# A change to a kernel

A Trainium2 kernel in raw Bass. Each change is traced through the code before it is run; then its result is given, and at the end why.

## The inputs

From the reference program:

~~~python
D_MODEL = 1024
BATCH = 1
SEQ = 1024
DEPTH = 1
MEM_LEN = 256
NORM_EPS = 1e-6
MLA_HEADS = 8
MLA_NOPE_DIM = 64
MLA_ROPE_DIM = 32
MLA_QK_DIM = MLA_NOPE_DIM + MLA_ROPE_DIM
MLA_V_DIM = 64
MLA_Q_RANK = 192
MLA_KV_RANK = 128
ROPE_BASE = 10000.0
Q_BLOCK = 128
HG_HEADS = 4
HG_KEY_DIM = 128
HG_VAL_DIM = 128
HG_CHUNK = 64
MLA_WIDTH = MLA_HEADS * MLA_V_DIM
HG_FWIDTH = HG_HEADS * HG_KEY_DIM
HG_WIDTH = HG_HEADS * HG_VAL_DIM
MIX_WIDTH = MLA_WIDTH + HG_WIDTH
IN_SIZES = (MLA_Q_RANK, MLA_KV_RANK, MLA_ROPE_DIM, HG_FWIDTH, HG_FWIDTH, HG_FWIDTH, HG_WIDTH, HG_WIDTH)
IN_WIDTH = sum(IN_SIZES)
X_HEADS = 4
X_HEAD_DIM = D_MODEL // X_HEADS
MOE_GROUPS = 8
MOE_PER_GROUP = 8
MOE_EXPERTS = MOE_GROUPS * MOE_PER_GROUP
MOE_TOP_K = 2
MOE_HIDDEN = 256
MOE_BLOCK = 128
_first_inputs = first_inputs
SSM_GROUP = 16
SSM_WIDTH = D_MODEL // 2
SSM_GROUPS = SSM_WIDTH // SSM_GROUP
SSM_STATE = 64
CONV_WIDTH = D_MODEL
CONV_K = 3
D_FF = 4 * D_MODEL
DT_MIN = 1e-3
DT_MAX = 1e-1
def setup_inputs(seed=0):
    out = dict(first_inputs(seed))
    for name, value in second_inputs(seed + 1).items():
        if name != "x":
            out[name + "_2"] = value
    return out
def setup_inputs(seed=0):
    import zlib
    import numpy as np
    out = dict(_drawn_inputs(seed))
    spreads = {}
    factors = {'norm_ffn': 8.0,
     'moe_w_group': 3.831,
     'moe_b_group': 8.0,
     'moe_w_expert': 4.103,
     'moe_b_expert': 8.0,
     'moe_w_gate': 3.809,
     'moe_w_up': 3.583,
     'moe_w_down': 3.585,
     'norm_mix_g_2': 59.373,
     'b_in_2': 59.419,
     'lam_re_2': 64.0,
     'lam_im_2': 64.0,
     'log_dt_2': 64.0,
     'ssm_b_re_2': 64.0,
     'ssm_b_im_2': 64.0,
     'ssm_c_re_2': 64.0,
     'ssm_c_im_2': 64.0,
     'ssm_d_2': 200.0,
     'w_glu_a_2': 3.276,
     'w_glu_b_2': 23.905,
     'conv_b_2': 200.0,
     'norm_mlp_g_2': 200.0,
     'norm_final_g_2': 22.885}
    for name, (base, spread) in spreads.items():
        noise = np.random.default_rng([zlib.crc32(name.encode()), seed]).standard_normal(out[name].shape)
        drawn = base * np.exp(spread * noise) if base else spread * noise
        out[name] = jnp.asarray(drawn.astype(out[name].dtype))
    for name, factor in factors.items():
        out[name] = (out[name] * factor).astype(out[name].dtype)
    return out
~~~

## The kernel

This version passes the check below. Parts that the changes do not touch are left out, as marked.

~~~python
import math
from contextlib import ExitStack
import numpy as np
import concourse.bass as bass
from concourse import mybir
P = 128
F32 = mybir.dt.float32
F32R = mybir.dt.float32r
BF16 = mybir.dt.bfloat16
I32 = mybir.dt.int32
ALU = mybir.AluOpType
ACT = mybir.ActivationFunctionType
AX = mybir.AxisListType.X
T = 1024
NT = T // P
D = 1024
KD = D // P
EPS = 1e-6
CH = 512
MH, NOPE, ROPE, VD = 8, 64, 32, 64
QK = NOPE + ROPE
QR, KVR = 192, 128
# ... lines 23 to 27 left out
MEM = 256
XH, XD = 4, 256
G, PG, E, EH = 8, 8, 64, 256
CAP = 64
PAIRED = E * CAP // P
OVB = 31
NBLK = PAIRED + OVB
SG, SC, SN = 32, 16, 64
# ... lines 36 to 45 left out
    def __init__(self, eng, sem, tally):
        self.eng, self.sem, self.tally = eng, sem, tally
# ... lines 48 to 52 left out
    def __init__(self, nc, ctx):
        self.nc, self.ctx, self.n, self.live, self.spent = nc, ctx, 0, [], []
        self.own = {}
        for e in ("vector", "scalar", "gpsimd", "tensor"):
            self.own[e] = (ctx.enter_context(nc.semaphore(f"{e}_step")), [0])
        self.arrived = [ctx.enter_context(nc.semaphore(f"weights{b}_arrived")) for b in range(2)]
        self.arrivals = [0, 0]
    def chain(self, name, eng):
        sem, tally = self.own[name]
        return Chain(eng, sem, tally)
    def sem(self, name):
        self.n += 1
        self.live.append(self.nc.alloc_semaphore(f"{name}_{self.n}"))
        return self.live[-1]
# ... lines 67 to 76 left out
def sbuf(ctx, nc, name, shape, dt=F32):
# ... lines 78 to 80 left out
    return tensor, nc.alloc_sbuf_tensor_at(other, shape, F32, offset=nc.sbuf_base - 4 * math.prod(shape[1:]))
# ... lines 82 to 85 left out
    rows = a["x"][0].rearrange("(m p) d -> p m d", p=P)
# ... lines 87 to 120 left out
def norm_transpose(c, name, src, dst, gain, tiles, keep=None):
# ... lines 122 to 129 left out
        squared, scale_ready, row_ready, turned, evacuated = [
            c.sem(f"{name}_{x}") for x in ("squared", "scale_ready", "row_ready", "turned", "evacuated")]
# ... lines 132 to 178 left out
def norm_split(c, name, src, dst, gain, tiles, room=None, loads=(), arrived=None, fetch=None,
               gain_in=None, ahead=None, first=None, stream=None, following=None, sums_of=None):
# ... lines 181 to 185 left out
    rows = lambda n: blocks[n][0][:, blocks[n][1]]
# ... lines 187 to 194 left out
        summed, rooted, inverted, row_ready, turned, high_ready, evacuated = [c.sem(f"{name}_{x}") for x in (
            "summed", "rooted", "inverted", "row_ready", "turned", "high_ready", "evacuated")]
# ... lines 197 to 299 left out
    def __init__(self, w, rows, src, evacuate, engine, tokens=None, then=None, finish=None, after=0,
                 ready=None):
        self.w, self.rows, self.evacuate, self.engine, self.then = w, rows, evacuate, engine, then
        self.src, self.nk, self.finish, self.after, self.ready = src, w.shape[1], finish, after, ready
        self.tokens = tokens or (lambda b: slice(b * P, (b + 1) * P))
class Stream:
    def __init__(self, c, ctx, name, kp=2, cuts=2):
        self.c, self.kp, self.cuts, self.started, self.precut = c, kp, cuts, 0, 0
        self.raw = sbuf(ctx, c.nc, f"{name}_raw", [P, 2, kp, CH])
        self.cut = sbuf(ctx, c.nc, f"{name}_cut", [P, cuts, 2, kp, CH])
# ... lines 310 to 314 left out
        for s, (_, _, w) in enumerate(self.pieces(jobs)[:2]):
# ... lines 316 to 320 left out
        raw, (high, _) = self.first_pieces(self.pieces(jobs)[0][2])
# ... lines 322 to 324 left out
        raw, (high, low) = self.first_pieces(self.pieces(jobs)[0][2])
# ... lines 326 to 331 left out
    n, started, before, precut = len(pieces), stream.started, list(c.arrivals), stream.precut
# ... lines 333 to 481 left out
        turned, high_ready, emptied = [c.sem(f"{name}_{x}") for x in ("turned", "high_ready", "emptied")]
# ... lines 483 to 508 left out
        turned = c.sem(f"{name}_turned")
# ... lines 510 to 547 left out
        scored, bias_ready, probs_ready, turned, mixed, stored = [
            c.sem(f"{name}_{x}") for x in
            ("scored", "bias_ready", "probs_ready", "turned", "mixed", "stored")]
# ... lines 551 to 650 left out
        scored, bias_ready, probs_ready, scaled, turned, mixed, stored = [
            c.sem(f"{name}_{x}") for x in
            ("scored", "bias_ready", "probs_ready", "scaled", "turned", "mixed", "stored")]
# ... lines 654 to 806 left out
def wide_norm(c, name, x, junk, ssq, width, gain, store=None):
# ... lines 808 to 847 left out
    do = c.chain("gpsimd", pool)
# ... lines 849 to 855 left out
        do(nc.gpsimd.affine_select(out=blocks(now), in_=blocks(c.ones[:]), compare_op=ALU.is_ge, fill=0.0,
                                   base=0, pattern=[[-w, P // w], [0, w]], channel_multiplier=1))
        do(nc.gpsimd.affine_select(out=blocks(now), in_=blocks(now), compare_op=ALU.is_ge, fill=0.0,
                                   base=w - 1, pattern=[[w, P // w], [0, w]], channel_multiplier=-1))
# ... lines 860 to 863 left out
    return bass.AP(tensor=a.tensor, offset=a.offset + offset, ap=[list(a.ap[0])] + [list(d) for d in dims])
# ... lines 865 to 871 left out
        whole, mine = lies("hg_whole", [P, 2, 2, T // 2], 48), lies("hg_mine", [P, 2, T], 56)
# ... lines 873 to 878 left out
        seeded, product, keys_grown, gathered, queries_grown, placed, corners = [per_slot(n) for n in (
            "seeded", "product", "keys_grown", "gathered", "queries_grown", "placed", "corners")]
        merged, turned, copied, update, stepped, summed, evacuated = [per_slot(n) for n in (
            "merged", "turned", "copied", "update", "stepped", "summed", "evacuated")]
        wide = lambda a, which: ps[:, 4 * a + 2 * which:4 * a + 2 * which + 2, :].rearrange(
            "p b (c t) -> p (b c) t", t=P)
# ... lines 885 to 1072 left out
    def __init__(self, c, mla_in, posi, cos, sin, kn, small, gains, room, bounds, keep, key):
        self.c, self.mla_in, self.posi, self.cos, self.sin, self.kn = c, mla_in, posi, cos, sin, kn
        self.rstd, self.under = small[:, 0:2], small[:, 2]
        self.gain, self.other = gains
        self.logits, self.lb, self.lb1 = bounds
        self.keep, self.key = keep, key
        half = NT * HALF
        take = lambda i: room[:, i * half:(i + 1) * half].rearrange("p (m d) -> p m d", d=HALF)
        self.ang, self.t, self.tables = take(0), take(1), [take(2 + i) for i in range(4)]
        self.pos = room[:, 6 * half:6 * half + NT]
        self.junk = room[:, 7 * half:7 * half + QR + KVR + ROPE]
        self.dve = self.act = None
        self.angle_ready, self.trig_ready, self.summed, self.rooted = [
            c.hold_sem(f"rope_{n}") for n in ("angle_ready", "trig_ready", "summed", "rooted")]
        self.apart, self.bounded = c.hold_sem("bounds_apart"), c.hold_sem("bounds_ready")
# ... lines 1088 to 1100 left out
        do = self.c.chain("scalar", act)
        parts = ((0, QR, self.rstd[:, 0]), (QR, KVR, self.rstd[:, 1]), (QR + KVR, ROPE, self.under))
# ... lines 1103 to 1138 left out
        do = self.c.chain("vector", dve)
# ... lines 1140 to 1172 left out
def mla_prepare(c, a, mla_in, side, qn, gains, onorm, values, gate, hT, scratch, qT, kT, v, rq):
# ... lines 1174 to 1176 left out
    at = [0]
# ... lines 1178 to 1193 left out
    with ExitStack() as ctx:
# ... lines 1195 to 1199 left out
        turned, w_in, q_made, kv_made, tables_made = [c.sem(f"prep_{n}") for n in (
            "turned", "weights_in", "q_made", "kv_made", "tables_made")]
# ... lines 1202 to 1218 left out
        with nc.Block() as block:
# ... lines 1220 to 1324 left out
            def _(dve):
                do = c.chain("vector", dve)
                wide = lambda t, n: t.unsqueeze(2).to_broadcast([P, MH, n])
                def take_low(m):
                    ps, sem = bank(("low", m), dve)
# ... lines 1330 to 1407 left out
def mix_first(c, a, x):
    nc = c.nc
    with ExitStack() as ctx:
# ... lines 1411 to 1422 left out
        with ExitStack() as hg:
# ... lines 1424 to 1448 left out
            low = lies("mix_low", [P, KD, T], 48)
# ... lines 1450 to 1455 left out
            with low_:
                stream = Stream(c, low_, "mix_w", kp=1, cuts=3)
                room = values[:].rearrange("p m v -> p (m v)")
# ... lines 1459 to 1505 left out
def add_jobs(c, src, w, x, back=None):
    nc = c.nc
    def add(i):
        at = slice(i * CH, (i + 1) * CH)
# ... lines 1510 to 1515 left out
class MemoryRows:
    TOP = 16 * 1024
    def __init__(self, c, a):
        nc = c.nc
        self.a, self.c = a, c
        at = nc.sbuf_top - self.TOP
        self.mem = nc.alloc_sbuf_tensor_at("x_mem", [P, MEM // P, D], F32, offset=at)
        self.gains = nc.alloc_sbuf_tensor_at("x_gains", [P, 2, D], F32, offset=at + 4 * D * MEM // P)
        self.probsT = nc.alloc_sbuf_tensor_at("x_probsT", [P, 2, MEM // P, CH], F32, offset=at)
        self.probs = nc.alloc_sbuf_tensor_at("x_probs", [P, 3, MEM], F32, offset=at + 8 * 1024)
        self.fetched = c.hold_sem("memory_fetched")
    def fetch(self, sp):
        a = self.a
        for t, src in ((self.mem[:], a["mem"][0].rearrange("(m p) d -> p m d", p=P)),
                       (self.gains[:, 0], a["norm_mem"].to_broadcast([P, D])),
                       (self.gains[:, 1], a["norm_cross"].to_broadcast([P, D]))):
            sp.dma_start(t, src).then_inc(self.fetched, 16)
class RowsNorm(Side):
    banks = 6
    def __init__(self, c, x, dst, gain, room, ssq, rstd):
        self.c, self.x, self.dst, self.gain, self.ssq, self.rstd = c, x, dst, gain, ssq, rstd
        self.junk, self.normed = room[:, 2 * D:3 * D], room[:, 0:2 * D].rearrange("p (b d) -> p b d", b=2)
        self.summed, self.rooted, self.inverted, self.row_ready, self.turned, self.high_ready, self.split = [
            c.hold_sem(f"x_rows_{n}") for n in (
                "summed", "rooted", "inverted", "row_ready", "turned", "high_ready", "split")]
# ... lines 1541 to 1580 left out
class KeyNorm(Side):
    def __init__(self, c, kv, q, ssq, q_ssq, squares, junk, gain, other):
        self.c, self.kv, self.q, self.ssq, self.q_ssq, self.gain, self.other = c, kv, q, ssq, q_ssq, gain, other
        self.squares, self.junk = squares, junk
        self.dve = self.act = None
        self.summed, self.rooted, self.q_summed = [c.hold_sem(f"x_k_{n}") for n in ("summed", "rooted", "q_summed")]
# ... lines 1587 to 1598 left out
        do = self.c.chain("vector", dve)
# ... lines 1600 to 1620 left out
        do = self.c.chain("scalar", act)
# ... lines 1622 to 1632 left out
def memory_attention(c, name, q, kv, kT, qT, gain, q_ssq, out, rows):
    nc = c.nc
    c.recycle(0)
    high, low = out
# ... lines 1637 to 1641 left out
    with ExitStack() as ctx:
# ... lines 1643 to 1648 left out
        scored, bias_ready, probs_ready, divided, turned, high_ready, stored = [c.sem(f"{name}_{x}") for x in (
            "scored", "bias_ready", "probs_ready", "divided", "turned", "high_ready", "stored")]
# ... lines 1651 to 1673 left out
        with nc.Block() as block:
            @block.tensor
            def _(pe):
                for k, (what, m, g) in enumerate(items):
                    if k >= 6:
                        pe.wait_ge(taken_in[k % 2], k // 2 - 2)
                    src = kv if what == "k" else q
# ... lines 1681 to 1758 left out
            def _(act):
                nc.scalar.activation(q_ssq, q_ssq, ACT.Sqrt, bias=c.eps[:, 0:1], scale=1.0 / XD).then_inc(rooted, 1)
                take_in(act, 0, lambda o, t: nc.scalar.activation(o, t, ACT.Copy))
                def exps(i):
# ... lines 1763 to 1783 left out
def cross_first(c, a, x):
    nc = c.nc
    kv_cols = 2 * XH * XD
    rows = c.memory
    with ExitStack() as ctx:
# ... lines 1789 to 1794 left out
        low = s("x_low", [P, KD, T])
        q = s("x_q", [P, NT, XH * XD])
        pair = (high, low)
        memT = [nc.alloc_sbuf_tensor_at(f"x_memT{i}", [P, KD, MEM], F32,
                                        offset=nc.sbuf_base - 4 * KD * MEM * (i + 1)) for i in range(2)]
# ... lines 1800 to 1807 left out
        small_in = c.hold_sem("x_gains_in")
        small = [(t[:], a[w][0].rearrange("(j p) -> p j", p=P)) for t, w in ((gain, "x_q_norm"), (other, "x_k_norm"))]
        room = q[:].rearrange("p m d -> p (m d)")[:, 0:3 * D]
        def fetch(sp):
            stream.begin(sp, kv_jobs)
            with nc.allow_non_contiguous_dma("small parameters"):
                for t, src in small:
                    sp.dma_start(t, src).then_inc(small_in, 16)
# ... lines 1816 to 1819 left out
        project(c, "x_kv_up", stream, kv_jobs, banks=MEM // P, following=q_jobs,
                side=RowsNorm(c, x, pair, rows.gains[:, 1], room, s("x_rows_ssq", [P, NT]), s("x_rows_rstd", [P, NT])))
        norms = KeyNorm(c, kv, q, ssq[:], q_ssq[:], kT[:].rearrange("p (a b) t -> p a (b t)", a=XH)[:, :, 0:XD],
                        rows.gains[:, :, 0:XD], gain[:], other[:])
# ... lines 1824 to 1836 stand in the diff
    down = 4 * 2 * (EH // P) * D
# ... lines 1838 to 1843 stand in the diff
    with ExitStack() as ctx:
        s = lambda n, shape, dt=F32: sbuf(ctx, nc, n, shape, dt)
        bias, lg = s("rt_bias", [P, 1, NE]), s("rt_logits", [P, NT, NE])
        loads = [(gain[:], a["norm_ffn"][0].rearrange("(p k) -> p k", p=P)),
                 (wr[:, :, 0:G], a["moe_w_group"][0].rearrange("(p k) n -> p k n", p=P)),
                 (wr[:, :, G:], a["moe_w_expert"][0].rearrange("(p k) n -> p k n", p=P)),
# ... lines 1850 to 1873 stand in the diff
        atblk = picks[:, 0:2 * NT * NBLK].rearrange("p (k m b) -> p k m b", k=2, b=NBLK)
        both, ones, before = s("rt_both", [P, NT, E], BF16), s("rt_ones", [P, P], BF16), s("rt_before", [P, P], BF16)
        nb, high = s("rt_nb", [P, 1, E]), s("rt_high", [P, 1, E])
        dest, blk, pos, val = [s(f"rt_{n}", [P, 2, NT]) for n in ("dest", "blk", "pos", "val")]
        free, rowv, tokv = s("rt_free", [P, NBLK]), s("rt_rowv", [P, NBLK]), s("rt_tokv", [P, NBLK])
        ps, ps_l, ps_b = psum(ctx, nc, "ffn_ps", 4), psum(ctx, nc, "ffn_logitsT_ps", 2), psum(ctx, nc, "ffn_logits_ps", 2)
        gain_loaded, loaded, summed, rooted, inverted, row_ready, turned, evacuated, made, taken, back, logits_ready = [
# ... lines 1881 to 1888 stand in the diff
            for b in range(BUF):
                eng.wait_ge(kept[b], 16 * len(range(b, NT, BUF)))
# ... lines 1891 to 1893 left out
        with nc.Block() as block:
            @block.sync
            def _(sp):
                with nc.allow_non_contiguous_dma("small parameters"):
                    for i, (t, src) in enumerate(loads):
                        sp.dma_start(t, src).then_inc(loaded if i else gain_loaded, 16)
                for n in range(2):
# ... lines 1901 to 1907 stand in the diff
                                                              allow_small_or_imprecise_dtypes=True).then_inc(indices, 1)
                it(ids8[:], [[0, NT], [1, 8]], 0, 0)
                it(tok[:], [[P, NT]], 0, 1)
                it(first_slot[:, 0], [[CAP, E]], 0, 0)
# ... lines 1912 to 1917 stand in the diff
                    if m >= BUF:
                        act.wait_ge(turned, m - BUF + 1)
                        act.wait_ge(kept[m % BUF], 16 * (m // BUF))
                    nc.scalar.activation(row(m), x[:, m], ACT.Square, accum_out=ssq[:, m:m + 1]).then_inc(summed, 1)
# ... lines 1922 to 1926 left out
                for m in range(NT):
                    act.wait_ge(row_ready, m + 1)
                    nc.scalar.dma_start(xn[m * P:(m + 1) * P, :], row(m)).then_inc(kept[m % BUF], 16)
# ... lines 1930 to 1934 left out
                for k, t in enumerate((ex, m2)):
                    act.wait_ge(exps, k + 1)
                    nc.scalar.activation(t[:], t[:], ACT.Exp).then_inc(exps_done, 1)
            @block.vector
            def _(dve):
# ... lines 1940 to 1962 left out
                v = nc.vector
                do(nc.vector.tensor_reduce(gm[:], lg[:, :, 0:G], AX, ALU.max))
# ... lines 1965 to 1982 stand in the diff
                                               oh[k][:].unsqueeze(2).to_broadcast([P, NT, G, PG]), ALU.mult))
                flat = [pick[k].rearrange("p m g l -> p m (g l)") for k in range(2)]
                nc.vector.tensor_tensor(both[:], flat[0], flat[1], ALU.add).then_inc(picked, 1)
                dve.wait_ge(exps_done, 2)
                do(v.tensor_reduce(gs[:], ex[:], AX, ALU.add))
                do(v.tensor_scalar(m1[:], m2[:], 1.0, None, ALU.add))
# ... lines 1989 to 1994 stand in the diff
                do(v.tensor_scalar(nb[:], nb[:], ROUND, None, ALU.add))
                do(v.tensor_scalar(nb[:], nb[:], -ROUND, None, ALU.add))
# ... lines 1997 to 2016 stand in the diff
                        v.tensor_scalar(atblk[:, k, m], idsb[:], blk[:, k, m:m + 1], val[:, k, m:m + 1],
# ... lines 2018 to 2030 stand in the diff
                def logits(m):
                    pe.wait_ge(evacuated, m + 1)
# ... lines 2033 to 2059 left out
                pe.wait_ge(indices, 6)
                pe.wait_ge(picked, 1)
# ... lines 2062 to 2067 left out
                ins.then_inc(ranked, 1)
                n = [(k, m) for k in range(2) for m in range(NT)]
                for i, (k, m) in enumerate(n):
                    pe.wait_ge(placed, i + 1)
                    ins = nc.tensor.matmul(ps_r[:, 2, :NBLK], atpos[:, k, m], atblk[:, k, m], start=(i == 0),
                                           stop=(i == len(n) - 1))
                ins.then_inc(filled, 1)
def wait_for(eng, sem, value):
    if not (isinstance(value, int) and value <= 0):
        eng.wait_ge(sem, value)
def expert_weights(c, ctx, name, small, parts, sem):
    return (sbuf(ctx, c.nc, f"{name}_wgu", [P, small * parts, 2, KD, EH]),
# ... lines 2080 to 2120 stand in the diff
        load_expert_weights(
            sp, self.a, (self.wgu, self.wd, self.gu_in, self.d_in), b % self.slots, self.parts, expert,
            (lambda: wait_for(sp, self.up_done, n - self.slots + 1),
# ... lines 2124 to 2141 stand in the diff
        self.nc.gpsimd.tensor_copy(self.irow[:, b:b + 1], source).then_inc(self.placed, 1)
        bound = pool.to_reg(2 * T - 1)
        pool.wait_ge(self.placed, n + 1)
        pool.wait_ge(self.res_ready, n + 1)
        pool.sem_inc(self.scatters, 1)
        self.nc.gpsimd.indirect_dma_start(
            out=self.y[:], out_offset=bass.IndirectOffsetOnAxis(ap=self.irow[:, b:b + 1], axis=0),
            in_=self.res[:, b % self.small], in_offset=None,
            bounds_check=bound, oob_is_err=False).then_inc(self.scattered[b], 16)
    def turn_rows(self, pe, n, b, use):
        pe.wait_ge(self.gathered[b], 16 * use + 16)
        wait_for(pe, self.rowsT_ready, n)
# ... lines 2154 to 2156 left out
        ins.then_inc(self.rows_turned, 1)
    def up(self, pe, n, b, use):
        pe.wait_ge(self.rowsT_ready, n + 1)
        w, i, each = b % self.slots, b % self.small, 32 * self.parts
        pe.wait_ge(self.gu_in[w], each * self.filled(b, use) + each)
# ... lines 2162 to 2167 left out
        ins.then_inc(self.up_done, 1)
# ... lines 2169 to 2175 left out
    def down(self, pe, n, b, use):
# ... lines 2177 to 2204 left out
    def gate(self, act, n, b):
        act.wait_ge(self.up_done, n + 1)
        wait_for(act, self.hid_ready, n - self.small + 1)
        self.nc.scalar.activation(self.gated[:, b % self.small], self.ps_h[:, b % self.small, :EH],
                                  ACT.Silu).then_inc(self.gated_ready, 1)
    def take_result(self, act, n, b, use):
        act.wait_ge(self.down_done, n + 1)
        earlier = b - self.small
        wait_for(act, self.scattered[earlier % self.depth], 16 * use + (16 if earlier >= 0 else 0))
        self.nc.scalar.activation(self.res[:, b % self.small].rearrange("p (h n) -> p h n", n=CH), self.ps_y[:],
                                  ACT.Copy).then_inc(self.res_ready, 1)
BUFS = 3
# ... lines 2217 to 2229 left out
def moe_first(c, a, x):
    nc = c.nc
    xn = nc.dram_tensor("ffn_rows", [T, D], F32).ap()
    y = c.results
    with ExitStack() as ctx:
        s = lambda n, shape, dt=F32: sbuf(ctx, nc, n, shape, dt)
        gain = s("ffn_gain", [P, KD])
        w1, w2 = c.shares
# ... lines 2238 to 2248 stand in the diff
                @block.sync
                def _(sp):
                    def body(n, b, use):
                        if not isinstance(n, int) or n >= 3:
                            st.load_weights(sp, n, b, n * 2)
                    over_blocks(sp, body)
                @block.gpsimd
# ... lines 2256 to 2264 stand in the diff
                        st.scatter(pool, n, b, n, use)
                    over_blocks(pool, body)
                    c.clear()
                    for b in range(BUFS):
                        pool.wait_ge(st.scattered[b], 16 * len(range(b, PAIRED, BUFS)))
                @block.tensor
                def _(pe):
# ... lines 2272 to 2274 left out
                    def body(n, b, use):
# ... lines 2276 to 2278 left out
                            st.up(pe, *nxt)
                        st.turn_hidden(pe, n, b)
                        st.down(pe, n, b, use)
# ... lines 2282 to 2289 stand in the diff
                        ids = ids_over[:, at]
                        n = ids.shape[-1]
                        do(nc.vector.tensor_tensor(over[:, :n], oend[:].to_broadcast([P, n, E]),
# ... lines 2293 to 2307 left out
                def _(act):
# ... lines 2309 to 2311 left out
                            st.gate(act, *nxt[:2])
                        st.take_result(act, n, b, use)
# ... lines 2314 to 2320 stand in the diff
                with eng.If(count > 0):
                    with eng.Fori(0, OVB) as j:
                        with eng.If(j < count):
                            body(j)
            with nc.Block() as block:
# ... lines 2326 to 2332 left out
                def _(pool):
                    def body(j):
# ... lines 2335 to 2337 left out
                        pool.sem_inc(blocks_out, 1)
# ... lines 2339 to 2360 left out
class ExpertSums:
    def __init__(self, c, x, places, residual, moved):
        self.c, self.nc, self.x, self.places, self.residual, self.moved = c, c.nc, x, places, residual, moved
        self.src = c.results.rearrange("(m p k) d -> p m k d", p=P, k=2)
        self.got = [c.sem(f"sum_rows{m}_in") for m in range(NT)]
        self.shared, self.first, self.added = [c.sem(f"sum_{n}") for n in ("shared", "first", "added")]
# ... lines 2367 to 2384 left out
    def scalar(self, act, m):
# ... lines 2386 to 2388 left out
        row = self.place(m)[:, 1]
# ... lines 2390 to 2440 left out
class Spaces:
    def __init__(self, c, a, relaid, u, first, second, third, small, first_free):
        nc = c.nc
        self.c, self.nc, self.a, self.relaid, self.u, self.first_free = c, nc, a, relaid, u, first_free
        Q = PAIRS
        wide = lambda t, n: t.rearrange("p (q n) -> p q n", n=n)
# ... lines 2447 to 2511 left out
class Convolution(Side):
    def __init__(self, c, convolve, source, high, low):
        self.c, self.convolve, self.source, self.high, self.low = c, convolve, source, high, low
        self.high_ready, self.low_ready = c.hold_sem("conv_high_ready"), c.hold_sem("conv_low_ready")
        self.dve = self.act = None
# ... lines 2517 to 2542 left out
class Split(Side):
    def __init__(self, c, src, pair, first):
        self.c, self.src, self.pair, self.first = c, src, pair, first
        self.high_ready, self.low_ready = [c.hold_sem(f"m2_split_{n}") for n in (
            "high_ready", "low_ready")]
# ... lines 2548 to 2559 left out
class Gelu(Side):
    banks = 4
    def __init__(self, c, y, z, high, low):
        self.c, self.y, self.z, self.high, self.low = c, y, z, high, low
        self.dve = self.act = self.pe = None
        self.gelu_ready, self.made, self.high_ready = [c.hold_sem(f"z_{n}") for n in ("gelu_ready", "made", "high_ready")]
        self.took = c.hold_sem("z_taken")
# ... lines 2567 to 2626 left out
class Parameters(Side):
    def __init__(self, spaces):
        self.x = spaces
        self.dve = self.act = None
# ... lines 2631 to 2650 left out
    def vector_steps(self, dve):
# ... lines 2652 to 2700 left out
        wide = lambda v: v.unsqueeze(2).to_broadcast([P, Q, SC])
# ... lines 2702 to 2735 left out
class Recurrence(Side):
# ... lines 2737 to 2739 left out
    def __init__(self, spaces, parameters):
        self.x, self.parameters = spaces, parameters
        self.dve = self.act = self.pe = self.sp = None
        self.spent = 0.0
    def when(self, n):
        first = n - n % 8
# ... lines 2746 to 2748 left out
    def vector(self, dve, s):
        if self.dve is None:
            self.dve = self.vector_steps(dve)
        over = s is None or self.piece_of_out(s)
# ... lines 2753 to 2997 left out
def mix_second(c, a, x):
# ... lines 2999 to 3002 left out
    with ExitStack() as ctx:
# ... lines 3004 to 3007 left out
        residual = nc.dram_tensor("residual", [P, NT * D], F32).ap()
# ... lines 3009 to 3143 left out
    def __init__(self, c, a, x, gain, junk, ssq, rstd):
        self.c, self.nc, self.a, self.x = c, c.nc, a, x
        self.gain, self.junk, self.ssq, self.rstd = gain, junk, ssq, rstd
        self.out = c.out[0].rearrange("(m p) d -> p m d", p=P)
        self.gain_in, self.summed, self.rooted, self.inverted, self.scaled = [c.sem(f"fin_{n}") for n in (
            "gain_in", "summed", "rooted", "inverted", "scaled")]
# ... lines 3150 to 3186 left out
def program(nc, a, out, stages=("mix", "cross", "moe", "mix2", "mlp")):
    with ExitStack() as ctx:
# ... lines 3189 to 3191 left out
        c.relaid = nc.dram_tensor("s5_laid_out", [P, S5_RAW + 8 * P + 9 * KD], F32).ap()
# ... lines 3193 to 3216 left out
~~~

## The check

Each version is built for the chip and then run in the instruction-level simulator with its race detector on. The run must end, and the outputs must be finite and agree with the reference within bounds. A version can fail by a data race, a semaphore race, a deadlock, NaN or inf, wrong values, a read of memory that it has not written, or a refusal by the build. The simulator fills memory that was never written with NaN and refuses most reads of bytes that still belong to an earlier tile.

## Change 1, to the kernel above

~~~diff
--- before.py
+++ after.py
@@ -1824,13 +1824,13 @@
         project(c, "x_q_up", stream, q_jobs, side=norms, following=out_jobs)
         memory_attention(c, "x_attn", q, kv, kT, hT, gain, q_ssq[:], pair, rows)
         project(c, "x_out", stream, out_jobs)
-def pick_first(nc, do, v, mx, ids, eq, oh):
-    wide = mx.unsqueeze(2).to_broadcast([P, NT, 8])
-    do(nc.vector.tensor_tensor(eq, v, wide, ALU.is_equal))
+def pick_first(nc, do, v, mx, first, ids, eq, oh):
+    wide = lambda t: t.unsqueeze(2).to_broadcast([P, NT, 8])
+    do(nc.vector.tensor_tensor(eq, v, wide(mx), ALU.is_equal))
     do(nc.vector.scalar_tensor_tensor(eq, eq, -8.0, ids, ALU.mult, ALU.add))
-    do(nc.vector.tensor_reduce(mx, eq, AX, ALU.min))
-    do(nc.vector.tensor_tensor(oh, eq, wide, ALU.is_equal))
-def router(c, a, x, gain, w1, w2, slot_tok, slot_row, oend, weights, xn):
+    do(nc.vector.tensor_reduce(first, eq, AX, ALU.min))
+    do(nc.vector.tensor_tensor(oh, eq, wide(first), ALU.is_equal))
+def router(c, a, x, gain, w1, w2, slot_tok, slot_row, oend, weights, xn, early):
     nc = c.nc
     c.recycle(0)
     NE = G + E
@@ -1838,6 +1838,8 @@
     over_weights = lambda name, shape, back: nc.alloc_sbuf_tensor_at(name, shape, F32, offset=nc.sbuf_base - back)
     hT = over_weights("ffn_hT", [P, KD, T], 3 * down + 4 * KD * T)
     wr = over_weights("rt_w", [P, KD, NE], down)
+    room, picks = [over_weights(f"rt_{n}", [P, k * NT * E], 3 * down + 4 * KD * T - 4 * at * NT * E)
+                   for n, k, at in (("room", 4, 0), ("picks", 2, 4))]
     lgT = over_weights("ffn_logitsT", [NE, T], down - 4 * KD * NE)
     kept_two = over_weights("ffn_normed_two", [P, 2, D], down - 4 * KD * NE - 4 * T)
     BUF = 7
@@ -1850,24 +1852,19 @@
                  (bias[:, 0, 0:G], a["moe_b_group"][0].unsqueeze(0).to_broadcast([P, G])),
                  (bias[:, 0, G:], a["moe_b_expert"][0].unsqueeze(0).to_broadcast([P, E]))]
         ssq, rstd = s("ffn_ssq", [P, NT]), s("ffn_rstd", [P, NT])
-        normed5 = s("ffn_normed_five", [P, 5, D])
-        inside = 4 * 5 * D
-        def over_rows(name, shape):
-            nonlocal inside
-            t = nc.alloc_sbuf_tensor_at(name, shape, F32, offset=nc.sbuf_base - inside)
-            inside -= 4 * math.prod(shape[1:])
-            return t
-        room, picks = over_rows("rt_room", [P, 4 * NT * E]), over_rows("rt_picks", [P, 2 * NT * E])
-        atpos = over_rows("rt_atpos", [P, 2, NT, P])
-        row = lambda m: normed5[:, m % BUF] if m % BUF < 5 else kept_two[:, m % BUF - 5]
+        own_two = s("ffn_normed_own", [P, 2, D])
+        row = lambda m: (early.rows[:, m % BUF] if m % BUF < BUFS else own_two[:, m % BUF - BUFS]
+                         if m % BUF < 5 else kept_two[:, m % BUF - 5])
+        atpos = own_two[:].rearrange("p b d -> p (b d)").rearrange("p (k m q) -> p k m q", k=2, q=P)
         ids8, tok = s("rt_ids8", [P, NT, 8]), s("rt_tok", [P, NT])
         first_slot = s("rt_first_slot", [P, 1, E])
         idsb = s("rt_idsb", [P, NBLK])
         gm, eq, gh = s("rt_gm", [P, NT]), s("rt_eq", [P, NT, 8]), s("rt_gh", [P, NT, 8])
         ex, gs = s("rt_ex", [P, NT, 8]), s("rt_gs", [P, NT])
-        prod, rank, low, dst = [room[:, i * NT * E:(i + 1) * NT * E].rearrange("p (m e) -> p m e", e=E)
-                                for i in range(4)]
+        prod, low, dst = [room[:, i * NT * E:(i + 1) * NT * E].rearrange("p (m e) -> p m e", e=E) for i in (0, 0, 1)]
+        mine = room[:, 2 * NT * E:4 * NT * E].rearrange("p (k m e) -> p k m e", k=2, e=E)
         prod = prod.rearrange("p m (g l) -> p m g l", l=PG)
+        first = s("rt_first", [P, NT])
         sel, m1, m2 = s("rt_sel", [P, NT, 8]), s("rt_m1", [P, NT]), s("rt_m2", [P, NT])
         oh = [s(f"rt_oh{k}", [P, NT, 8]) for k in range(2)]
         pick = [picks[:, k * NT * E:(k + 1) * NT * E].rearrange("p (m g l) -> p m g l", g=G, l=PG) for k in range(2)]
@@ -1881,8 +1878,8 @@
             c.sem(f"ffn_{n}") for n in ("gain_loaded", "loaded", "summed", "rooted", "inverted", "row_ready", "turned",
                                         "evacuated", "logits_made", "logits_taken", "logits_back", "logits_ready")]
         kept = [c.sem(f"ffn_kept{b}") for b in range(BUF)]
-        indices, exps, exps_done, picked, ranked, placed, filled = [c.sem(f"rt_{n}") for n in (
-            "indices", "exps", "exps_done", "picked", "ranked", "placed", "filled")]
+        indices, exps, exps_done, picked, ranked, placed, filled, summed_up = [c.sem(f"rt_{n}") for n in (
+            "indices", "exps", "exps_done", "picked", "ranked", "placed", "filled", "summed_up")]
         ps_r = ps
         sums = lambda m: ps[:, 2 * (m % 2):2 * (m % 2) + 2, :].rearrange("p b (k t) -> p (b k) t", t=P)
         def rows_kept(eng):
@@ -1901,7 +1898,11 @@
                     load_expert_weights(sp, a, weights, n, 2, 2 * n)
                 sp.wait_ge(logits_ready, 2)
                 rows_kept(sp)
-                load_expert_weights(sp, a, weights, 2, 2, 4)
+                load_down(sp, a, weights, 2, 2, 4)
+                for h, i, free in ((1, 0, None), (1, 1, None), (0, 0, summed_up), (0, 1, filled)):
+                    if free:
+                        sp.wait_ge(free, 1)
+                    load_half(sp, a, weights, 2, 2, 4, h, i)
             @block.gpsimd
             def _(pool):
                 it = lambda t, pat, base, mul: nc.gpsimd.iota(t, pat, base=base, channel_multiplier=mul,
@@ -1912,6 +1913,13 @@
                 it(idsb[:], [[1, NBLK]], 0, 0)
                 nc.gpsimd.tensor_copy(ones[:], c.ones[:]).then_inc(indices, 1)
                 nc.gpsimd.tensor_copy(before[:], c.before[:]).then_inc(indices, 1)
+                pool.wait_ge(turned, NT)
+                rows_kept(pool)
+                for b in range(BUFS):
+                    nc.gpsimd.memset(early.rows[:, b], 0.0).then_inc(early.cleared, 1)
+                pool.wait_ge(early.cleared, BUFS)
+                for n in range(BUFS):
+                    early.gather(pool, n, n, None)
             @block.scalar
             def _(act):
                 def root(m):
@@ -1965,18 +1973,15 @@
                 nc.vector.tensor_tensor(ex[:], lg[:, :, 0:G], gm[:].unsqueeze(2).to_broadcast([P, NT, G]),
                                         ALU.subtract).then_inc(exps, 1)
                 dve.wait_ge(indices, 6)
-                rows_kept(dve)
-                pick_first(nc, do, lg[:, :, 0:G], gm[:], ids8[:], eq[:], gh[:])
+                pick_first(nc, do, lg[:, :, 0:G], gm[:], first[:], ids8[:], eq[:], gh[:])
                 do(nc.vector.tensor_tensor(prod, lg[:, :, G:].rearrange("p m (g l) -> p m g l", l=PG),
                                            gh[:].unsqueeze(3).to_broadcast([P, NT, G, PG]), ALU.mult))
                 do(nc.vector.tensor_reduce(sel[:], prod.rearrange("p m g l -> p m l g"), AX, ALU.add))
                 do(nc.vector.tensor_reduce(m1[:], sel[:], AX, ALU.max))
-                do(nc.vector.tensor_copy(gm[:], m1[:]))
-                pick_first(nc, do, sel[:], gm[:], ids8[:], eq[:], oh[0][:])
+                pick_first(nc, do, sel[:], m1[:], first[:], ids8[:], eq[:], oh[0][:])
                 do(nc.vector.scalar_tensor_tensor(sel[:], oh[0][:], -1e30, sel[:], ALU.mult, ALU.add))
                 do(nc.vector.tensor_reduce(m2[:], sel[:], AX, ALU.max))
-                do(nc.vector.tensor_copy(gm[:], m2[:]))
-                pick_first(nc, do, sel[:], gm[:], ids8[:], eq[:], oh[1][:])
+                pick_first(nc, do, sel[:], m2[:], first[:], ids8[:], eq[:], oh[1][:])
                 nc.vector.tensor_tensor(m2[:], m2[:], m1[:], ALU.subtract).then_inc(exps, 1)
                 for k in range(2):
                     do(nc.vector.tensor_tensor(pick[k], gh[:].unsqueeze(3).to_broadcast([P, NT, G, PG]),
@@ -1989,6 +1994,8 @@
                 do(v.tensor_tensor(gs[:], gs[:], m1[:], ALU.mult))
                 do(v.reciprocal(w1, gs[:]))
                 do(v.tensor_tensor(w2, w1, m2[:], ALU.mult))
+                for k in range(2):
+                    do(v.tensor_scalar(val[:, k], tok[:], 2.0, float(k + 1), ALU.mult, ALU.add))
                 dve.wait_ge(ranked, 1)
                 do(v.tensor_scalar(nb[:, 0], ps_r[:, 1, :E], -float(CAP), 0.0, ALU.add, ALU.max))
                 do(v.tensor_scalar(nb[:], nb[:], 1.0 / P, (P - 0.5) / P - 0.5, ALU.mult, ALU.add))
@@ -1997,20 +2004,22 @@
                 do(v.tensor_tensor_scan(oend[:, 0], c.ones[:, :E], nb[:, 0], 0.0, ALU.mult, ALU.add))
                 do(v.tensor_tensor(high[:], oend[:], nb[:], ALU.subtract))
                 do(v.tensor_scalar(high[:], high[:], float(P), float(E * CAP - CAP), ALU.mult, ALU.add))
-                do(v.tensor_copy(rank.rearrange("p m e -> p (m e)"), ps_r[:, 0]))
-                do(v.tensor_scalar(low, rank, float(CAP), None, ALU.is_lt))
+                rank = ps_r[:, 0].rearrange("p (m e) -> p m e", e=E)
                 do(v.tensor_tensor(first_slot[:], first_slot[:], high[:], ALU.subtract))
-                do(v.tensor_tensor(low, low, first_slot[:].to_broadcast([P, NT, E]), ALU.mult))
                 do(v.tensor_tensor(dst, rank, high[:].to_broadcast([P, NT, E]), ALU.add))
+                do(v.scalar_tensor_tensor(low, rank, float(CAP), first_slot[:].to_broadcast([P, NT, E]),
+                                          ALU.is_lt, ALU.mult))
                 do(v.tensor_tensor(dst, dst, low, ALU.add))
                 for k in range(2):
-                    do(v.tensor_tensor(rank, dst, pick[k].rearrange("p m g l -> p m (g l)"), ALU.mult))
-                    do(v.tensor_reduce(dest[:, k], rank, AX, ALU.add))
-                    do(v.tensor_scalar(val[:, k], tok[:], 2.0, float(k + 1), ALU.mult, ALU.add))
+                    do(v.tensor_tensor(mine[:, k], dst, pick[k].rearrange("p m g l -> p m (g l)"), ALU.mult))
+                v.tensor_reduce(dest[:].rearrange("p k m -> p (k m)"), mine.rearrange("p k m e -> p (k m) e"), AX,
+                                ALU.add).then_inc(summed_up, 1)
+                dve.wait_ge(summed_up, 1)
                 do(v.tensor_scalar(blk[:], dest[:], 1.0 / P, 0.5 / P - 0.5, ALU.mult, ALU.add))
                 do(v.tensor_scalar(blk[:], blk[:], ROUND, None, ALU.add))
                 do(v.tensor_scalar(blk[:], blk[:], -ROUND, None, ALU.add))
                 do(v.scalar_tensor_tensor(pos[:], blk[:], -float(P), dest[:], ALU.mult, ALU.add))
+                rows_kept(dve)
                 for k in range(2):
                     for m in range(NT):
                         v.tensor_scalar(atpos[:, k, m], c.row[:], pos[:, k, m:m + 1], None, ALU.is_equal)
@@ -2018,13 +2027,14 @@
                                         ALU.is_equal, ALU.mult).then_inc(placed, 1)
                 dve.wait_ge(filled, 1)
                 do(v.tensor_scalar(free[:], ps_r[:, 2, :NBLK], 0.0, 4.0 * T, ALU.is_equal, ALU.mult))
-                do(v.tensor_scalar(rowv[:], ps_r[:, 2, :NBLK], -1.0, None, ALU.add))
-                do(v.tensor_scalar(tokv[:], rowv[:], 0.5, -0.25, ALU.mult, ALU.add))
+                do(v.tensor_scalar(tokv[:], ps_r[:, 2, :NBLK], 0.5, -0.75, ALU.mult, ALU.add))
                 do(v.tensor_scalar(tokv[:], tokv[:], ROUND, None, ALU.add))
                 do(v.tensor_scalar(tokv[:], tokv[:], -ROUND, None, ALU.add))
                 do(v.tensor_tensor(tokv[:], tokv[:], free[:], ALU.add))
+                nc.vector.tensor_copy(early.itok[:], tokv[:, 0:BUFS]).then_inc(early.indexed, BUFS)
+                do(v.tensor_copy(slot_tok, tokv[:]))
+                do(v.tensor_scalar(rowv[:], ps_r[:, 2, :NBLK], -1.0, None, ALU.add))
                 do(v.tensor_tensor(rowv[:], rowv[:], free[:], ALU.add))
-                do(v.tensor_copy(slot_tok, tokv[:]))
                 do(v.tensor_copy(slot_row, rowv[:]))
             @block.tensor
             def _(pe):
@@ -2080,41 +2090,65 @@
             sbuf(ctx, c.nc, f"{name}_wd", [P, small * parts, EH // P, D]),
             [sem(f"{name}_gate_up_in{b}") for b in range(small)], [sem(f"{name}_down_in{b}") for b in range(small)])
 def load_expert_weights(sp, a, weights, w, parts, expert, before=(lambda: None, lambda: None)):
-    wgu, wd, gu_in, d_in = weights
     before[0]()
     for h in range(parts):
-        for i, name in enumerate(("moe_w_gate", "moe_w_up")):
-            src = a[name][0, bass.ds(expert + h, 1)].rearrange("o (p k) n -> p (o k n)", p=P)
-            sp.dma_start(wgu[:, w * parts + h, i].rearrange("p k n -> p (k n)"), src).then_inc(gu_in[w], 16)
+        for i in range(2):
+            load_half(sp, a, weights, w, parts, expert, h, i)
     before[1]()
+    load_down(sp, a, weights, w, parts, expert)
+def load_half(sp, a, weights, w, parts, expert, h, i):
+    wgu, gu_in = weights[0], weights[2]
+    src = a[("moe_w_gate", "moe_w_up")[i]][0, bass.ds(expert + h, 1)].rearrange("o (p k) n -> p (o k n)", p=P)
+    sp.dma_start(wgu[:, w * parts + h, i].rearrange("p k n -> p (k n)"), src).then_inc(gu_in[w], 16)
+def load_down(sp, a, weights, w, parts, expert):
+    wd, d_in = weights[1], weights[3]
     for h in range(parts):
         src = a["moe_w_down"][0, bass.ds(expert + h, 1)].rearrange("o (p k) n -> p (o k n)", p=P)
         sp.dma_start(wd[:, w * parts + h].rearrange("p k n -> p (k n)"), src).then_inc(d_in[w], 16)
+class Gathers:
+    def __init__(self, c, name, sem, xn, slot_tok, depth, rows, itok):
+        self.nc, self.xn, self.slot_tok, self.depth, self.rows, self.itok = c.nc, xn, slot_tok, depth, rows, itok
+        self.gathered = [sem(f"{name}_gathered{b}") for b in range(depth)]
+        self.cleared, self.indexed, self.gathers = [sem(f"{name}_{x}") for x in ("cleared", "indexed", "gathers")]
+        self.rows_turned = None
+    def gather(self, pool, n, b, column):
+        nc, d = self.nc, self.depth
+        if column is not None:
+            source = self.slot_tok[:, bass.ds(column if isinstance(column, int) else pool.snap(column), 1)]
+            wait_for(pool, self.rows_turned, n - d + 1)
+            nc.gpsimd.tensor_copy(self.itok[:, b:b + 1], source).then_inc(self.indexed, 1)
+        bound = pool.to_reg(T - 1)
+        pool.wait_ge(self.indexed, n + 1)
+        pool.sem_inc(self.gathers, 1)
+        nc.gpsimd.indirect_dma_start(
+            out=self.rows[:, b], out_offset=None, in_=self.xn[:],
+            in_offset=bass.IndirectOffsetOnAxis(ap=self.itok[:, b:b + 1], axis=0),
+            bounds_check=bound, oob_is_err=False).then_inc(self.gathered[b], 16)
 class ExpertSteps:
-    def __init__(self, c, ctx, name, a, xn, y, gain, slot_tok, slot_row, depth, small, parts, slots, weights=None, like=None):
+    def __init__(self, c, ctx, name, a, xn, y, gain, slot_tok, slot_row, depth, small, parts, slots, weights, gathers, like=None):
         self.nc, self.c, self.a, self.xn, self.y, self.gain = c.nc, c, a, xn, y, gain
         self.depth, self.small, self.parts, self.slots = depth, small, parts, slots
         self.slot_tok, self.slot_row = slot_tok, slot_row
         s = lambda n, shape, dt=F32: sbuf(ctx, c.nc, f"{name}_{n}", shape, dt)
         d, e = depth, small
-        self.wgu, self.wd, self.gu_in, self.d_in = weights or expert_weights(c, ctx, name, slots, parts, c.sem)
+        self.wgu, self.wd, self.gu_in, self.d_in = weights
+        self.rows, self.gathered, self.gather = gathers.rows, gathers.gathered, gathers.gather
         if like:
-            self.rows, self.rowsT, self.itok, self.irow = like.rows, like.rowsT, like.itok, like.irow
+            self.rowsT, self.irow = like.rowsT, like.irow
             self.gated, self.hid, self.hidT, self.res = like.gated, like.hid, like.hidT, like.res
             self.ps_t, self.ps_h, self.ps_u, self.ps_y = like.ps_t, like.ps_h, like.ps_u, like.ps_y
         else:
-            self.rows, self.rowsT = s("rows", [P, d, D]), s("rowsT", [P, e, KD, P])
-            self.itok, self.irow = s("itok", [P, d], I32), s("irow", [P, d], I32)
+            self.rowsT, self.irow = s("rowsT", [P, e, KD, P]), s("irow", [P, d], I32)
             self.gated, self.hid, self.hidT = s("gated", [P, e, EH]), s("hid", [P, e, EH]), s("hidT", [P, e, 2, P])
             self.res = s("res", [P, e, D])
             self.ps_t, self.ps_h = psum(ctx, c.nc, f"{name}_pt", 2), psum(ctx, c.nc, f"{name}_ph", 2)
             self.ps_u, self.ps_y = psum(ctx, c.nc, f"{name}_pu", 1), psum(ctx, c.nc, f"{name}_py", 2)
         m = c.sem
-        self.gathered = [m(f"{name}_gathered{b}") for b in range(d)]
         self.scattered = [m(f"{name}_scattered{b}") for b in range(d)]
-        self.placed, self.gathers, self.scatters = [m(f"{name}_{x}") for x in ("placed", "gathers", "scatters")]
-        self.indexed, self.rows_turned, self.rowsT_ready, self.up_done, self.gated_ready = [
-            m(f"{name}_{x}") for x in ("indexed", "rows_turned", "rowsT_ready", "up_done", "gated_ready")]
+        self.placed, self.scatters = [m(f"{name}_{x}") for x in ("placed", "scatters")]
+        self.rows_turned, self.rowsT_ready, self.up_done, self.gated_ready = [
+            m(f"{name}_{x}") for x in ("rows_turned", "rowsT_ready", "up_done", "gated_ready")]
+        gathers.rows_turned = self.rows_turned
         self.hid_ready, self.hid_turned, self.hidT_ready, self.down_done, self.res_ready = [
             m(f"{name}_{x}") for x in ("hid_ready", "hid_turned", "hidT_ready", "down_done", "res_ready")]
     def load_weights(self, sp, n, b, expert):
@@ -2124,18 +2158,6 @@
              lambda: wait_for(sp, self.down_done, n - self.slots + 1)))
     def filled(self, b, use):
         return use * (self.depth // self.slots) + b // self.slots
-    def gather(self, pool, n, b, column):
-        nc, d = self.nc, self.depth
-        source = self.slot_tok[:, bass.ds(column if isinstance(column, int) else pool.snap(column), 1)]
-        wait_for(pool, self.rows_turned, n - d + 1)
-        nc.gpsimd.tensor_copy(self.itok[:, b:b + 1], source).then_inc(self.indexed, 1)
-        bound = pool.to_reg(T - 1)
-        pool.wait_ge(self.indexed, n + 1)
-        pool.sem_inc(self.gathers, 1)
-        nc.gpsimd.indirect_dma_start(
-            out=self.rows[:, b], out_offset=None, in_=self.xn[:],
-            in_offset=bass.IndirectOffsetOnAxis(ap=self.itok[:, b:b + 1], axis=0),
-            bounds_check=bound, oob_is_err=False).then_inc(self.gathered[b], 16)
     def scatter(self, pool, n, b, column, use):
         source = self.slot_row[:, bass.ds(column if isinstance(column, int) else pool.snap(column), 1)]
         wait_for(pool, self.scattered[b], 16 * use)
@@ -2238,11 +2260,13 @@
         slot_tok, slot_row = s("slot_tok", [P, NBLK], I32), s("slot_row", [P, NBLK], I32)
         ov_expert, ov_count, oend = s("ov_expert", [1, OVB], I32), s("ov_count", [1, 1], I32), s("rt_oend", [P, 1, E])
         weights = expert_weights(c, ctx, "moe", 3, 2, c.hold_sem)
-        router(c, a, x, gain, w1[:], w2[:], slot_tok[:], slot_row[:], oend, weights, xn)
+        rows, itok = s("moe_rows", [P, BUFS, D]), s("moe_itok", [P, BUFS], I32)
+        gathers = Gathers(c, "moe", c.hold_sem, xn, slot_tok, BUFS, rows, itok)
+        router(c, a, x, gain, w1[:], w2[:], slot_tok[:], slot_row[:], oend, weights, xn, gathers)
         c.recycle(0)
         with ExitStack() as run:
-            st = ExpertSteps(c, run, "moe", a, xn, y, gain, slot_tok, slot_row, BUFS, 1, 2, 3, weights)
-            cleared, numbered = c.sem("moe_rows_cleared"), c.sem("moe_over_blocks_numbered")
+            st = ExpertSteps(c, run, "moe", a, xn, y, gain, slot_tok, slot_row, BUFS, 1, 2, 3, weights, gathers)
+            numbered = c.sem("moe_over_blocks_numbered")
             ids_over, oe = sbuf(run, nc, "ov_ids", [P, OVB]), sbuf(run, nc, "ov_ends", [P, OVB])
             over = sbuf(run, nc, "ov_before", [P, 16, E])
             with nc.Block() as block:
@@ -2256,9 +2280,6 @@
                 def _(pool):
                     nc.gpsimd.iota(ids_over[:], [[1, OVB]], base=0, channel_multiplier=0,
                                    allow_small_or_imprecise_dtypes=True).then_inc(numbered, 1)
-                    for n in range(3):
-                        pool.wait_ge(cleared, n + 1)
-                        st.gather(pool, n, n, n)
                     def body(n, b, use):
                         if nxt := ahead(n, b, use, 3):
                             st.gather(pool, nxt[0], nxt[1], nxt[0])
@@ -2282,8 +2303,6 @@
                     over_blocks(pe, body)
                 @block.vector
                 def _(dve):
-                    for b in range(BUFS):
-                        nc.vector.memset(st.rows[:, b], 0.0).then_inc(cleared, 1)
                     do = c.chain("vector", dve)
                     dve.wait_ge(numbered, 1)
                     for at in (slice(0, 16), slice(16, OVB)):
@@ -2314,7 +2333,8 @@
                     over_blocks(act, body)
             c.recycle(0)
             one = (weights[0][:, 0:1], weights[1][:, 0:1], [c.sem("over_gate_up_in")], [c.sem("over_down_in")])
-            st = ExpertSteps(c, run, "over", a, xn, y, gain, slot_tok, slot_row, 1, 1, 1, 1, one, st)
+            st = ExpertSteps(c, run, "over", a, xn, y, gain, slot_tok, slot_row, 1, 1, 1, 1, one,
+                             Gathers(c, "over", c.sem, xn, slot_tok, 1, rows, itok), st)
             blocks_out = c.sem("over_blocks_out")
             def each(eng, body):
                 count = eng.value_load(ov_count[0:1, 0:1], min_val=0, max_val=OVB)
~~~

### Trace

1. Hunks in order.
 - `pick_first` takes a separate `first` [P, NT]; `router` takes `early`.
 - `room` (8 KiB) and `picks` (4 KiB) become `over_weights` views placed relative to `nc.sbuf_base`.
 - `normed5` (20 KiB) becomes `own_two` (8 KiB) plus `early.rows`; `atpos` lies in `own_two`. `prod` and `low` share room quarter 0, `dst` is quarter 1, `mine` is quarters 2 and 3.
 - New semaphore `summed_up`.
 - Sync splits the slot 2 load: down half, gate/up halves (1,0), (1,1), then (0,0) after `summed_up` and (0,1) after `filled`.
 - The Pool engine clears `early.rows` and issues three gathers inside the router.
 - Vector: `rows_kept` moves later, `val` moves earlier, `rank` is read from PSUM, one reduction serves both picks, and `early.itok` is written there.
 - `load_half`, `load_down` and `Gathers` are new; `ExpertSteps` takes its gather buffers from them.
 - `moe_first` allocates `rows`, `itok` after `weights` and before `router`. The old clear and first three gathers leave the expert block.

2. `pick_first`: equality reads `mx`, the minimum goes to `first`, `oh` compares with `first`. For the second call `mx` is `m1`, which survives for the subtract of `m2`; the removed copies into `gm` have no other printed use. Each step goes through `do`. Closed.

3. Early gathers: the vector copy into `early.itok` gives `.then_inc(early.indexed, BUFS)`, a count of 3. `gather(pool, n, n, None)` waits for 1, 2, 3; all are met by the single increment. Later, n=3 does its Pool copy, reaching 4, and waits for 4. `rows_turned` is None only while `column` is None, and `ExpertSteps` sets it before any later gather. For n=3 the wait on `rows_turned` is 3-3+1=1, so slot 0 has been read. The counts close.

4. The PSUM `rank`: `dst` has one PSUM input and one SBUF input, as does the `scalar_tensor_tensor` for `low`. The Trainium skill's PSUM page allows VectorE at most one PSUM tensor input, so these are legal. The arithmetic is also the same: (rank < 64) times (first_slot - high), plus rank + high. `tokv` = 0.5·(v-1) - 0.25 = 0.5v - 0.75. Closed.

5. Where do the overlays land? `over_weights` is `offset=nc.sbuf_base - back`, evaluated inside `router`. `down` = 4·2·2·1024 = 16384. `expert_weights(..., 3, 2, ...)` allocates `wgu` [P, 6, 2, 8, 256], 96 KiB, then `wd` [P, 6, 2, 1024], 48 KiB. Let B be the end of `wd`. Then `wd` is B-48K to B, and slot 2 of `wgu` is B-80K to B-48K. With the base at B, `hT` at back 80K would exactly fill slot 2 of `wgu`; `wr`, `lgT` and `kept_two` (2304+4096+8192 = 14592 bytes) would fit in slot 2's 16 KiB of `wd`.

6. Is the base still B? The diff adds `rows, itok = s("moe_rows", [P, BUFS, D]), s("moe_itok", [P, BUFS], I32)` between `weights` and `router`. That is 3·4096 = 12288 bytes plus at least 12. Does `nc.sbuf_base` move with an allocation? The body of `sbuf` is left out, but the printed users settle it: a tensor is returned together with an alias at `nc.sbuf_base - 4 * math.prod(shape[1:])`, and the removed `over_rows` laid views at `nc.sbuf_base - inside` immediately after allocating `normed5`. Both make sense only if the base is the end of the latest allocation. So the base is now about B+12300, and no `back` value was raised.

7. New places, with padding of `itok` ignored:
 - `hT`: about B-68K to B-36K. Its last 12 KiB lie on `wd` slot 0 (B-48K to B-32K).
 - `room`: about B-68K to B-60K. In `wgu` slot 2, half (0,0) is B-80K to -72K, (0,1) is -72K to -64K and (1,0) is -64K to -56K. So `room` straddles (0,1) and (1,0).
 - `picks`: about B-60K to B-56K, on (1,0), with a few bytes on (1,1).
 - `wr`: B-4084 to B-1780; `lgT`: B-1780 to B+2316; `kept_two`: B+2316 to B+10508. `rows` occupies B to B+12288, so `lgT` and `kept_two` lie on `rows`.

8. First trips of the norm. `row(0)`, `row(1)`, `row(2)` are `early.rows` slots at B, B+4096, B+8192. `row(5)` is `kept_two[:, 0]` at B+2316 to B+6412, which covers the tail of `row(0)` and the start of `row(1)`; `row(6)` covers the rest of `row(1)` and part of `row(2)`. ACT's Square writes `row(m)`, and its waits are under `if m >= BUF`, with BUF = 7. At m=5 no wait for the transposes of rows 0 and 1, or for `kept[0]`/`kept[1]`, applies there. The store `nc.scalar.dma_start(xn[...], row(m))` reads the same bytes. Even if all Squares ran before all stores on ACT's queue, the normalised rows would share bytes. Nothing printed orders these accesses.

9. The loads against `room` and `picks`. Sync waits for `logits_ready` at 2 and `rows_kept(sp)`, then issues (1,0) with `free` None. Its destination B-64K to B-56K holds the upper half of shifted `room` (`mine`) and almost all of `picks`. Vector writes `pick[k]` and `mine` after the logits arrive, with no wait on `gu_in[2]`. So the DMA write and the vector accesses are unordered. The guards confirm the intended map: `summed_up` guards (0,0), where unshifted `room` would lie, and `filled` guards (0,1), where unshifted `picks` would lie. With the shift they protect other bytes.

10. `load_expert_weights(sp, a, weights, n, 2, 2 * n)` for n=0 also fills `wd` slot 0, on which `hT`'s k=5..7 now lie. Sync waits for nothing before this load, so nothing printed orders it against the accesses to `hT`; steps 8 and 9 do not need this pair.

11. The Pool clear: after `turned` reaches NT and `rows_kept`, the memset of slot 0 writes B to B+4096, over `lgT`'s last 2316 bytes per partition. `lgT` is filled by the logits path and read back after the transposes, and the Pool waits on no logits semaphore. This is another unordered pair, and zeros could enter the logits.

12. Could the shift be harmless through a refusal or an exact alias instead? `alloc_sbuf_tensor_at` is used for aliasing throughout and accepts overlaps. The offsets remain multiples of 4, so F32 operands stay aligned if padding is too. Space stays about the same: `own_two` and `rows`, which moves earlier, together take what `normed5` took. No refusal is indicated.

13. Weighing: the counts and formulas close, but the two allocations placed before `router` move every overlay up by over 12 KiB. The overlaps in steps 8, 9 and 11 exist on every schedule and nothing orders them. Wrong numbers would follow, but a race detector should meet the unordered accesses first, probably at the normed rows or the early weight loads. The forecast is a data race.

Verdict before the run: it fails with a data race (chance of passing: 4 in 100).

### Result

The version was refused by the build.

~~~text
AssertionError: SBUF tensor ffn_hT_10067 offset=130252 not aligned to 32
  line 3220, in program: STAGES[st](c, a, x)
  line 2265, in moe_first: router(c, a, x, gain, w1[:], w2[:], slot_tok[:], slot_row[:], oend, weights, xn, gathers)
  line 1839, in router: hT = over_weights("ffn_hT", [P, KD, T], 3 * down + 4 * KD * T)
  line 1838, in <lambda>: over_weights = lambda name, shape, back: nc.alloc_sbuf_tensor_at(name, shape, F32, offset=nc.sbuf_base - back)
~~~

## Trying a fix

Step 6 found the fault. `moe_itok` ends 12 bytes past a 32-byte boundary, so `nc.sbuf_base` is 212172 and `ffn_hT`, 81920 lower, gets 130252. Padding alone would leave step 7's overlaps. The weights must again be the last allocation before `router`, so both gather buffers go first.

~~~diff
--- before.py
+++ after.py
@@ -2260,6 +2260,6 @@
         slot_tok, slot_row = s("slot_tok", [P, NBLK], I32), s("slot_row", [P, NBLK], I32)
         ov_expert, ov_count, oend = s("ov_expert", [1, OVB], I32), s("ov_count", [1, 1], I32), s("rt_oend", [P, 1, E])
+        rows, itok = s("moe_rows", [P, BUFS, D]), s("moe_itok", [P, BUFS], I32)
         weights = expert_weights(c, ctx, "moe", 3, 2, c.hold_sem)
-        rows, itok = s("moe_rows", [P, BUFS, D]), s("moe_itok", [P, BUFS], I32)
         gathers = Gathers(c, "moe", c.hold_sem, xn, slot_tok, BUFS, rows, itok)
         router(c, a, x, gain, w1[:], w2[:], slot_tok[:], slot_row[:], oend, weights, xn, gathers)
~~~

With the weights last, `room` lies on half (0,0), `picks` on half (0,1), and `wr`, `lgT` and `kept_two` in slot 2 of `wd`, as the load waits assume. The 252-byte `slot_tok` precedes other tensors, so starts are likely rounded to 32 and the weights end aligned. The space total grows by at most 20 bytes. A capacity limit or an ordering fault in the early gathers could still show, but their printed counts close. Chance of passing: 85 in 100.

The patched version passed the check.

The pass confirms that the reordering clears the refusal and that the early gathers and split loads satisfy the check; it was not run on a chip. It does not show what step 7's overlaps would have done, since no run had them. The patch cures the fault and gives up no printed part of the change. "The weights must again be the last allocation" is too strong: raised `back` values would be another way, not run. The rounding of starts was a guess at the left-out body of `sbuf`.

## Why change 1 failed

The rule, offsets aligned to 32, comes from the message. Every `back` here is a multiple of 32, so a view at `nc.sbuf_base - back` takes the remainder of the latest allocation's end, and where that end lies also decides which bytes the view covers. Before the change the 144 KiB of expert weights ended at that base, so the views were accepted and lay on slot 2. The reordering alone restores both; `itok` needs no padding.

On a chip. The build refuses this version, so no program exists and nothing reaches a chip.

The trace in hindsight. Step 12 went wrong. Step 6 had already counted "12288 bytes plus at least 12", and step 7 set "padding of `itok` ignored". Step 12 then tested only 4-byte alignment ("The offsets remain multiples of 4") and concluded "No refusal is indicated". The printed sizes showed the risk: `back` is 81920 and the `rows` buffer 12288, both multiples of 32, while `[P, BUFS]` in I32 is 12 bytes. The aliases at `nc.sbuf_base - 4 * math.prod(shape[1:])` also expect the base at the exact end of a tensor.

The byte figures of steps 5 to 7 recount correctly, but the overlaps were never run: the build stops at `hT`. The patched version does not have that shift. Step 13 ranked a run-time race first, although a build check comes before any run, and its forecast of a data race was wrong. Its claim that "nothing orders them" also goes further than step 8's "Nothing printed orders these accesses", since parts of the scalar and vector programs are left out.

To carry over. When a tensor is newly allocated ahead of views placed at `nc.sbuf_base - back`, recount where the latest allocation ends, and check both the remainder modulo 32 and whether each view still lies on the tensor it is meant to overlay.
